# A change to a kernel

A Trainium2 kernel in raw Bass. Each change is traced through the code before it is run; then its result is given, and at the end why.

## The inputs

From the reference program:

~~~python
D_MODEL = 1024
BATCH = 1
SEQ = 2048
DEPTH = 1
GRID_W = 64
CTX_LEN = 256
D_MIX = D_MODEL
D_CONF = D_MIX // 4
D_SC = D_MIX // 4
GLA_HEADS = 4
GLA_DK = D_MIX // 4 // GLA_HEADS
GLA_DV = D_MIX // 2 // GLA_HEADS
GLA_RANK = 16
GLA_TAU = 16.0
GLA_CHUNK = 32
CONF_K = 31
SC_K = 3
N_EXPERTS = 16
EC_FACTOR = 2
D_EXPERT = D_MODEL
EPS = 1e-6
CONF_IN = 2 * D_CONF
GLA_QK = GLA_HEADS * GLA_DK
GLA_V = GLA_HEADS * GLA_DV
SC_IN = 3 * D_SC
OFF_Q = CONF_IN
OFF_K = OFF_Q + GLA_QK
OFF_V = OFF_K + GLA_QK
OFF_AF = OFF_V + GLA_V
OFF_AB = OFF_AF + GLA_RANK
OFF_R = OFF_AB + GLA_RANK
OFF_SC = OFF_R + GLA_V
D_IN = OFF_SC + SC_IN
SPLITS = [OFF_Q, OFF_K, OFF_V, OFF_AF, OFF_AB, OFF_R, OFF_SC]
kernel_name = 'hybrid_conformer_gla_shortconv_ec_moe_dit'
_drawn_inputs = setup_inputs
def setup_inputs(seed: int = 0) -> dict:
    key = jax.random.key(seed)
    ks = jax.random.split(key, 32)
    f32 = jnp.float32
    nrm = lambda k, shape, scale: jax.random.normal(k, shape, f32) * scale
    L = DEPTH
    return {
        'x': nrm(ks[0], (BATCH, SEQ, D_MODEL), 1.0),
        'c': nrm(ks[1], (BATCH, D_MODEL), 1.0),
        'ctx': nrm(ks[2], (BATCH, CTX_LEN, D_MODEL), 1.0),
        'c_ctx': nrm(ks[3], (D_MODEL,), 1.0),
        'ada_w': nrm(ks[4], (L, D_MODEL, 6 * D_MODEL), 0.5 * D_MODEL ** -0.5),
        'ada_b': nrm(ks[5], (L, 6 * D_MODEL), 0.02),
        'norm1_w': 1.0 + nrm(ks[6], (L, D_MODEL), 0.02),
        'norm2_w': 1.0 + nrm(ks[7], (L, D_MODEL), 0.02),
        'w_in': nrm(ks[8], (L, D_MODEL, D_IN), D_MODEL ** -0.5),
        'conf_dw_w': nrm(ks[9], (L, CONF_K, D_CONF), CONF_K ** -0.5),
        'conf_dw_b': nrm(ks[10], (L, D_CONF), 0.02),
        'conf_ln_w': 1.0 + nrm(ks[11], (L, D_CONF), 0.02),
        'conf_ln_b': nrm(ks[12], (L, D_CONF), 0.02),
        'gla_wa_f': nrm(ks[13], (L, GLA_RANK, GLA_QK), GLA_RANK ** -0.5),
        'gla_ba_f': nrm(ks[14], (L, GLA_QK), 0.02),
        'gla_wa_b': nrm(ks[15], (L, GLA_RANK, GLA_QK), GLA_RANK ** -0.5),
        'gla_ba_b': nrm(ks[16], (L, GLA_QK), 0.02),
        'gla_gn_w': 1.0 + nrm(ks[17], (L, GLA_V), 0.02),
        'sc_w': nrm(ks[18], (L, SC_K, D_SC), SC_K ** -0.5),
        'sc_b': nrm(ks[19], (L, D_SC), 0.02),
        'w_out': nrm(ks[20], (L, D_MIX, D_MODEL), D_MIX ** -0.5),
        'router_w': nrm(ks[21], (L, D_MODEL, N_EXPERTS), D_MODEL ** -0.5),
        'exp_w1': nrm(ks[22], (L, N_EXPERTS, D_MODEL, D_EXPERT), D_MODEL ** -0.5),
        'exp_w3': nrm(ks[23], (L, N_EXPERTS, D_MODEL, D_EXPERT), D_MODEL ** -0.5),
        'exp_w2': nrm(ks[24], (L, N_EXPERTS, D_EXPERT, D_MODEL), D_EXPERT ** -0.5),
        'final_norm_w': 1.0 + nrm(ks[25], (D_MODEL,), 0.02),
    }
def setup_inputs(seed=0):
    import zlib
    import numpy as np
    out = dict(_drawn_inputs(seed))
    spreads = {}
    factors = {'ctx': 6.679,
     'c_ctx': 8.0,
     'norm1_w': 6.098,
     'norm2_w': 23.129,
     'conf_dw_b': 64.0,
     'conf_ln_w': 200.0,
     'conf_ln_b': 200.0,
     'gla_wa_f': 3.759,
     'gla_ba_f': 64.0,
     'gla_wa_b': 2.969,
     'gla_ba_b': 64.0,
     'gla_gn_w': 64.0,
     'sc_b': 64.0,
     'final_norm_w': 22.204}
    for name, (base, spread) in spreads.items():
        noise = np.random.default_rng([zlib.crc32(name.encode()), seed]).standard_normal(out[name].shape)
        drawn = base * np.exp(spread * noise) if base else spread * noise
        out[name] = __import__('jax').numpy.asarray(drawn.astype(out[name].dtype))
    for name, factor in factors.items():
        out[name] = (out[name] * factor).astype(out[name].dtype)
    return out
~~~

## The kernel

This version passes the check below. Parts that the changes do not touch are left out, as marked.

~~~python
import math
from contextlib import ExitStack
import concourse.bass as bass
from concourse import mybir
F32 = mybir.dt.float32
F32R = mybir.dt.float32r
BF16 = mybir.dt.bfloat16
F16 = mybir.dt.float16
I32 = mybir.dt.int32
U32 = mybir.dt.uint32
ALU = mybir.AluOpType
ACT = mybir.ActivationFunctionType
AX = mybir.AxisListType
P = 128
D = 1024
KD = D // P
# ... lines 17 to 19 left out
NT = L // P
# ... lines 21 to 34 left out
NE = 16
# ... lines 36 to 59 left out
def rsqrt(nc, link, y, x, t):
    link(nc.vector.tensor_scalar(y.bitcast(I32), x.bitcast(I32), 1, None, ALU.logical_shift_right))
    link(nc.vector.tensor_scalar(y.bitcast(I32), y.bitcast(I32), -1.0, float(0x5F3759DF), ALU.mult, ALU.add))
    for _ in range(3):
        link(nc.vector.tensor_tensor(t, y, y, ALU.mult))
        link(nc.vector.scalar_tensor_tensor(t, t, -0.5, x, ALU.mult, ALU.mult))
        link(nc.vector.scalar_tensor_tensor(y, t, 1.5, y, ALU.add, ALU.mult))
def phase_project(nc, v, sem, block, low, top, tail):
# ... lines 68 to 144 left out
    with ExitStack() as st:
# ... lines 146 to 186 left out
        bank, (zb, bvk, bu, bsf, bsb) = v.bank[0:NBANK], v.bank[NBANK:8]
        tpb = [zb, bvk, bu, bsf]
        S = {n: sem("b_" + n) for n in (
# ... lines 190 to 192 left out
            "logits_ready", "head_exps", "head_products", "v_turned",
# ... lines 194 to 209 left out
      "k_read": (S["k_read"], NJ), "o_read": (S["o_read"], 4 * HEADS),
                  "logits_ready": (S["logits_ready"], NJ)}
# ... lines 212 to 216 left out
        def wait(eng, s, value):
            if value > 0:
                eng.wait_ge(S[s], value)
# ... lines 220 to 261 left out
        def back_step(dve, g, k):
# ... lines 263 to 265 left out
            nc.vector.scalar_tensor_tensor(v.state[g][B, c, :], v.state[g][B, c + 1, :], v.pair_decay[B, g, c:c + 1],
                                           v.state[g][B, c, :], ALU.mult, ALU.add).then_inc(backward[g], 1)
        @block.sync
        def _(sp):
# ... lines 270 to 275 left out
            def gate_weights(h):
                if h >= 2:
                    sp.wait_ge(S["logits_ready"], 5 * (h - 1))
# ... lines 279 to 284 left out
            def part_loads(j):
# ... lines 286 to 296 left out
                wait(sp, "logits_ready", j)
# ... lines 298 to 401 left out
        def _(pool):
# ... lines 403 to 414 left out
            pool.memset(v.ident[:, :], 0.0).then_inc(S["constants_set"], 1)
# ... lines 416 to 419 left out
            pool.affine_select(out=v.ident[:, :], in_=v.ident[:, :], compare_op=ALU.not_equal, fill=1.0,
# ... lines 421 to 443 left out
        def _(act):
            def split(i):
# ... lines 446 to 449 left out
                nc.scalar.activation(weights_of(i)[0][:, :, 0:m], raw_of(i)[:, :, 0:m], ACT.Copy).then_inc(S["w_hi_ready"], 1)
            def evict(u):
# ... lines 452 to 457 left out
                if kind == "g":
                    wait(act, "tap_added", CONF_K * g_tiles.index(i))
                    nc.scalar.activation(zbuf[:, n * NB:(n + 1) * NB], src, ACT.Copy).then_inc(S["act_read"], 1)
# ... lines 461 to 467 left out
                nc.scalar.activation(stage[slot_of[u]][0:m, 0:w], src,
                                     ACT.Silu if kind == "r" else ACT.Copy).then_inc(S["act_read"], 1)
            def logs(j):
                w = span(j)[1]
                act.wait_ge(S["logits_ready"], j + 1)
# ... lines 473 to 479 left out
            def value_rows(j):
# ... lines 481 to 484 left out
                nc.scalar.activation(vtok[:, 0:np_, :], bvk[:, 0:np_ * P], ACT.Copy).then_inc(S["v_read"], 1)
# ... lines 486 to 510 left out
            def key_rows(j):
# ... lines 512 to 514 left out
                nc.scalar.activation(ktok[:, 0:np_, :], bvk[:, 0:np_ * P], ACT.Copy).then_inc(S["k_read"], 1)
            def early_scores(j):
# ... lines 517 to 519 left out
                nc.scalar.activation(pt[:, :, :], bsf[:, :].rearrange("p (j i) -> p j i", i=P), ACT.Copy
                                     ).then_inc(S["early_copied"], 1)
            def update(j):
# ... lines 523 to 525 left out
                nc.scalar.activation(ust[B, 0:np_, :], bu[B, 0:np_ * P], ACT.Copy).then_inc(S["u_read"], 1)
            def outputs(j):
# ... lines 528 to 530 left out
                nc.scalar.activation(ost[:, :], bsf[:, :], ACT.Copy).then_inc(S["o_read"], 1)
# ... lines 532 to 543 left out
            def normal(i):
                act.wait_ge(S["roots_ready"], i // 2 + 1)
                nc.scalar.activation(xb[i % NX][:, :], xb[i % NX][:, :], ACT.Copy, scale=rst[:, i:i + 1]
# ... lines 547 to 607 left out
        def _(dve):
# ... lines 609 to 622 left out
            def deferred(d):
# ... lines 624 to 636 left out
                nc.vector.scalar_tensor_tensor(to, xb[d % 5][:, :], col, to, ALU.mult, ALU.add).then_inc(S["piece_added"], 1)
# ... lines 638 to 640 left out
            def rows():
                dve.wait_ge(S["rows_loaded"], 48)
                dve.wait_ge(S["mods_turned"], 1)
                nc.vector.tensor_tensor(m16[:, :], bsf[0:16, 0:P], a16[:, :], ALU.add).then_inc(S["rows_ready"], 1)
                nc.vector.tensor_tensor(m8, bsf[0:8, P:2 * P], a8, ALU.add).then_inc(S["rows_link"], 1)
                dve.wait_ge(S["rows_link"], 1)
                nc.vector.scalar_tensor_tensor(m8, m8, 1.0, n8, ALU.add, ALU.mult).then_inc(S["rows_ready"], 1)
            def masks(j):
# ... lines 649 to 654 left out
                nc.vector.scalar_tensor_tensor(pt[:, :, :], v.ident[:, :].unsqueeze(1).to_broadcast(wide), 1.0, pt[:, :, :],
                                               ALU.add, ALU.mult).then_inc(S["masked"], 1)
            def decays(j):
# ... lines 658 to 665 left out
                nc.vector.tensor_tensor_scan(bs[F, 0:w], begin[F, 0:w], ke[F, 0:w], 0.0, ALU.mult, ALU.add)
                nc.vector.tensor_tensor_scan(bs[B, 0:w][:, ::-1], begin[B, 0:w], ke[B, 0:w][:, ::-1], 0.0,
                                             ALU.mult, ALU.add).then_inc(S["head_products"], 1)
# ... lines 669 to 679 left out
                nc.vector.tensor_tensor(gsum[:, 0:np_], end2[:, :, 0], end2[:, :, 1], ALU.add).then_inc(S["head_products"], 1)
# ... lines 681 to 711 left out
            def forward(j):
# ... lines 713 to 718 left out
                for t in range(nf):
# ... lines 720 to 722 left out
                    else:
                        of = t - 1 if t else (1 if c0 == 2 else 3)
                        nc.vector.scalar_tensor_tensor(ust[F, t, :], ust[F, of, :], v.pair_decay[F, h, c0 + t:c0 + t + 1],
                                                       bu[F, t * P:(t + 1) * P], ALU.mult, ALU.add
                                                       ).then_inc(S["forward_ready"], 1)
            def tap(ch, k):
# ... lines 729 to 732 left out
                if k == 0:
                    dve.wait_ge(S["z_ready"], 4 * (ch + 1))
                    wait(dve, "conv_stored", 16 * ch)
                    nc.vector.tensor_scalar(acc[:, :], zbuf[:, :], wcol, v.vcol[:, R_DWB + ch:R_DWB + ch + 1],
                                            ALU.mult, ALU.add).then_inc(S["tap_added"], 1)
# ... lines 738 to 740 left out
                nc.vector.scalar_tensor_tensor(a3[:, :, lo:hi], z3[:, :, lo + s:hi + s], wcol,
                                               a3[:, :, lo:hi], ALU.mult, ALU.add).then_inc(S["tap_added"], 1)
# ... lines 743 to 756 left out
            link(nc.vector.tensor_scalar(st2, st1, 1.0, None, ALU.add))
# ... lines 758 to 764 left out
            for g in range(4):
                nc.vector.tensor_copy(pick2[32 * g:32 * g + 32, :], v.ident[32 * g:32 * g + 32, 32 * g:32 * g + 2]
# ... lines 767 to 775 left out
            link(nc.vector.tensor_tensor(modt, bvk[:, 0:32].rearrange("p (j s) -> p s j", s=2),
                                         v.vcol[:, R_AB:R_AB + 16].unsqueeze(1).to_broadcast([P, 2, 16]), ALU.add))
            link(nc.vector.tensor_copy(v.shift1[:, :, :], modt[:, :, 0:8]))
            nc.vector.scalar_tensor_tensor(v.scale1[:, :, :], modt[:, :, 8:16], 1.0,
                                           v.vcol[:, R_N1:R_N1 + 8].unsqueeze(1).to_broadcast([P, 2, 8]),
                                           ALU.add, ALU.mult).then_inc(S["mod_ready"], 1)
# ... lines 782 to 825 left out
        def _(pe):
# ... lines 827 to 842 left out
            def turn_rows(n):
# ... lines 844 to 847 left out
                for t, i in enumerate(groups[g]):
                    last = nc.tensor.transpose(tpb[n % 4][:, t * P:(t + 1) * P], xb[i % NX][:, k * P:(k + 1) * P],
                                               v.ident[:, :])
# ... lines 851 to 879 left out
            def logits(j):
# ... lines 881 to 886 left out
                nc.tensor.matmul(zb[:, 0:w], wab[:, h % 2, :], af[:, 0:w], start=True, stop=True
                                 ).then_inc(S["logits_ready"], 1)
            def turn(src, j, signal):
                for t in range(span(j)[1] // P):
                    last = nc.tensor.transpose(bvk[:, t * P:(t + 1) * P], src[:, t * P:(t + 1) * P], v.ident[:, :])
# ... lines 892 to 927 left out
            nc.tensor.transpose(bu[:, 0:2 * KD], crow, v.ident[0:2 * KD, 0:2 * KD]).then_inc(S["c_turned"], 1)
# ... lines 929 to 935 left out
            nc.tensor.transpose(zb[:, 0:NVR], vrow[0:NVR, :], v.ident[0:NVR, 0:NVR]).then_inc(S["vectors_turned"], 1)
# ... lines 937 to 939 left out
            for u in range(NSLOT):
                if u in (17, 19, 21):
                    sum_pieces((u - 17) // 2)
                if u == 22:
                    pe.wait_ge(S["mods_read"], 1)
                    nc.tensor.transpose(bsf[0:16, 0:P], mcol[:, 0:16], v.ident[:, :])
                    nc.tensor.transpose(bsf[0:8, P:2 * P], mcol[:, 16:24], v.ident[:, :]).then_inc(S["mods_turned"], 1)
# ... lines 947 to 968 left out
def tail_stage(nc, v, sem, low, high):
    NBK, TILES = L // NB, NB // P
    HALF = D // 2
    NQ = 2 * NT
# ... lines 973 to 976 left out
        def take(name, shape, dt=F32):
            tile = nc.alloc_sbuf_tensor_at(name, shape, dt, offset=at[0])
            at[0] += -(-math.prod(shape[1:]) * 4 // 32) * 32
            return tile
        return take, at
    if True:
        AREA = KD * NB * 4
        def area(n, part):
            return place(low + (4 * part + n) * AREA)[0]
        cat = [area(0, i)(f"cat{i}", [P, KD, NB]) for i in range(2)]
        take = area(0, 1)
        sr_first, scu_first = [take(f"srf{i}", [P, NB]) for i in range(2)], take("scuf", [P, 3, NB + 2])
        wo_hi, wo_lo = ([area(1 + i, part)(f"{n}{i}", [P, 4, D], F32R) for i in range(2)]
                        for part, n in enumerate(("wo_hi", "wo_lo")))
        raw = [area(1 + i, 1)(f"wo_raw{i}", [P, 4, D]) for i in range(2)]
        take = area(3, 0)
        ct_hi = [take(f"ct_hi{i}", [P, KD, P], F32R) for i in range(2)]
        ct_lo = [take(f"ct_lo{i}", [P, KD, P], F32R) for i in range(2)]
        take = area(3, 1)
        mb, h2t = take("mb", [P, 3, D]), take("h2t", [P, KD, P])
        take, at = place(high + HEADS * (L // P + 2) * DV * 4)
        qp = [take(f"qp{i}", [P, NB]) for i in range(2)]
        sq, rs = [take(f"sq{i}", [P, NB]) for i in range(2)], [take(f"rs{i}", [P, NB]) for i in range(2)]
        ones = take("ones", [P, P])
        sr = [take(f"sr{i}", [P, NB]) for i in range(2)]
        v.rows_at = at[0]
# ... lines 1003 to 1009 stand in the diff
        def gates_of(i):
            return (sr_first if i < HEADS else sr)[i % 2]
        def short_of(m):
            return scu_first if m < 2 else scu
        by, (bt, bl, bm, bi, bn) = v.bank[0:3], v.bank[3:8]
        S = {n: sem("d_" + n) for n in (
            "ones_set", "conv_loaded", "query_loaded0", "query_loaded1", "query_ahead0", "query_ahead1", "gate_loaded0", "gate_loaded1", "short_loaded",
            "w_loaded0", "w_loaded1", "w_hi_ready", "w_lo_ready",
            "mean_ready", "centred", "squares_ready", "squares_summed", "log_ready", "root_ready", "scaled",
            "inter_ready", "added", "gated", "silu_ready", "short_product", "short_link", "short_ready",
# ... lines 1020 to 1026 stand in the diff
        def norm_bank(i):
            return bl if i < HEADS and i % 2 else bn
        def query_of(i):
            return sr[i % 2] if i in (2, 3) else qp[i % 2]
        def query_sem(i):
            return S[f"query_ahead{i % 2}"] if i in (2, 3) else S[f"query_loaded{i % 2}"]
        def done(eng, *names):
            for n in names:
                eng.wait_ge(*v.done[n])
        def stages_done(eng, r):
            for s, n in v.stage_done[r]:
                eng.wait_ge(s, n)
        def wait(eng, s, value):
            if value > 0:
                eng.wait_ge(S[s], value)
        def mixing(q):
            n, k = q // 8 + 1, q % 8
            return [(n, k)] if n < NBK else []
        def block_in(sp, n):
            if n >= 2:
                sp.wait_ge(S["cat_lo_ready"], TILES * (n - 1))
            if n == 1:
                sp.wait_ge(S["gated"], HEADS)
                sp.wait_ge(S["short_ready"], 2)
            wait(sp, "centred", n)
            for ch in range(2):
# ... lines 1053 to 1075 left out
                r = OFF_SC + j * DCONF + ch * P
                sp.dma_start(short_of(m)[:, j, to:to + hi - lo], v.uT[r:r + P, LC + lo:LC + hi]
                             ).then_inc(S["short_loaded"], 16)
        def sync_ahead(sp, r):
            if r == 2:
                done(sp, "area2")
                block_in(sp, 0)
                for i in range(HEADS):
                    query_in(sp, i)
                stages_done(sp, 2)
                gate_in(sp, 0)
                gate_in(sp, 1)
            if r == 4:
                stages_done(sp, 4)
                short_in(sp, 0)
            if r == 5:
                short_in(sp, 1)
            if r == 7:
                gate_in(sp, 2)
                gate_in(sp, 3)
        def sync_body(sp):
            done(sp, "multiplied", "rows_stored")
            block_in(sp, 1)
            sp.dma_start(mb[:, :, :], v.modrows.rearrange("(j n) -> j n", n=D).partition_broadcast(P)
                         ).then_inc(S["mods_loaded"], 16)
            query_in(sp, HEADS)
# ... lines 1102 to 1108 stand in the diff
                    query_in(sp, HEADS * n + 1)
                short_in(sp, 2 * n)
                gate_in(sp, HEADS * n)
                gate_in(sp, HEADS * n + 1)
                if n > 1:
                    block_in(sp, n)
                query_in(sp, HEADS * n + 2)
                short_in(sp, 2 * n + 1)
                query_in(sp, HEADS * n + 3)
                gate_in(sp, HEADS * n + 2)
                gate_in(sp, HEADS * n + 3)
            sp.wait_ge(S["recycled"], 1)
            sp.wait_ge(S["gated"], HEADS * NBK)
            v.route.gate_loads(sp)
            sp.wait_ge(S["y_ready"], NQ)
            v.route.first_expert(sp)
            sp.wait_ge(S["aff_ready"], NT)
            v.route.weights_out(sp)
        def pool_ahead(pool, r):
            if r == 0:
                done(pool, "logits_ready")
                pool.memset(ones[:, :], 1.0).then_inc(S["ones_set"], 1)
            if r in (4, 6):
                done(pool, f"area{r}")
                i = r // 2 - 2
                pool.dma_start(raw[i][:, :, :], v.w_out[0, 4 * i * P:4 * (i + 1) * P, :].rearrange("(k p) n -> p k n", p=P)
                               ).then_inc(S[f"w_loaded{i}"], 16)
        def pool_body(pool):
            def x_in(t):
                if t >= 2:
                    pool.wait_ge(S[f"x2_stored{t % 2}"], 16 * (t // 2))
                pool.dma_start(xt[t % 2][:, :], v.x[0, t * P:(t + 1) * P, :]).then_inc(S[f"x_loaded{t % 2}"], 16)
            def store(t):
                pool.wait_ge(S["x2_ready"], 2 * t + 2)
                pool.dma_start(v.x2d[t * P:(t + 1) * P, :], xt[t % 2][:, :]).then_inc(S[f"x2_stored{t % 2}"], 16)
                pool.wait_ge(S["h2_ready"], t + 1)
# ... lines 1145 to 1150 stand in the diff
                store(t)
                if t + 2 < NT:
                    x_in(t + 2)
                if t == 2:
                    pool.wait_ge(S["left"], 4)
                    v.recycle()
                    pool.sem_inc(S["recycled"], 1)
                if t == NT - 4:
                    pool.wait_ge(S["gated"], HEADS * NBK)
                    v.route.masks(pool)
                if t == NT - 3:
                    v.route.tables(pool)
            for i in range(2):
                pool.wait_ge(S[f"x2_stored{i}"], 8 * NT)
                pool.wait_ge(S[f"h2_stored{i}"], 8 * NT)
        def pe_mean(pe, n):
            pe.wait_ge(S["conv_loaded"], 32 * (n + 1))
            wait(pe, "log_ready", 5 * (n - 1) + 1)
            for ch in range(2):
                last = nc.tensor.matmul(bm[:, :], ones[:, :], cat[n % 2][:, ch, :], start=(ch == 0), stop=(ch == 1))
            last.then_inc(S["mean_ready"], 1)
        def pe_spread(pe, n):
            pe.wait_ge(S["centred"], n + 1)
            for ch in range(2):
                pe.wait_ge(S["squares_ready"], 6 * n + ch + 1)
# ... lines 1176 to 1212 left out
                pe_inter(pe, 2)
                pe_inter(pe, 3)
            if r in (5, 6):
                pe_norm(pe, 2 * (r - 5))
                pe_norm(pe, 2 * (r - 5) + 1)
        def tensor_body(pe):
            def multiply(q):
                t, half = divmod(q, 2)
                if half == 0:
                    pe.wait_ge(S["cat_lo_ready"], t + 1)
                wait(pe, "y_read", q - 2)
                c = slice(half * HALF, (half + 1) * HALF)
                for k in range(KD):
                    if t == 0:
                        pe.wait_ge(S["w_lo_ready"], k + 1)
                    last = mm3(nc, by[q % 3][:, :], ct_hi[t % 2][:, k, :], ct_lo[t % 2][:, k, :],
                               wo_hi[k // 4][:, k % 4, c], wo_lo[k // 4][:, k % 4, c], start=(k == 0), stop=(k == KD - 1))
                last.then_inc(S["y_ready"], 1)
            def turn(t, b):
                pe.wait_ge(S["h2_ready"], t + 1)
                apart = t == NT - 1 and b == 1
                if not apart:
                    wait(pe, "turn_read", 2 * t + b)
                for j in range(4):
                    k = 4 * b + j
# ... lines 1238 to 1263 stand in the diff
                    pe.wait_ge(S["recycled"], 1)
                    pe.wait_ge(S["gated"], HEADS * NBK)
                for _ in range({NQ - 1: 4, NQ: 1, NQ + 2: 3}.get(q, 0)):
                    v.route.gate(pe, n_gate)
                    n_gate += 1
            pe.wait_ge(S["aff_ready"], NT // 2)
            pe.wait_ge(S["y_read"], NQ - 2)
            v.route.turn_weights(pe, 0)
            for _ in range(4):
                v.route.gate(pe, n_gate)
                n_gate += 1
            pe.wait_ge(S["aff_ready"], NT)
            v.route.turn_weights(pe, 1)
            v.route.n_gate = n_gate
        def w_high(act, k):
            act.wait_ge(S[f"w_loaded{k // 4}"], 16)
            nc.scalar.activation(wo_hi[k // 4][:, k % 4, :], raw[k // 4][:, k % 4, :], ACT.Copy).then_inc(S["w_hi_ready"], 1)
        def act_square(act, n, s):
            wait(act, "squares_summed", 6 * n + s - 1)
            if s < 2:
                act.wait_ge(S["centred"], n + 1)
            else:
                act.wait_ge(S["added"], HEADS * n + s - 1)
            nc.scalar.activation(sq[s % 2][:, :], cat[n % 2][:, s, :], ACT.Square).then_inc(S["squares_ready"], 1)
        def act_root(act, n, r):
# ... lines 1289 to 1329 left out
                act_root(act, 0, 1)
                act_root(act, 0, 2)
                w_high(act, 3)
            if r == 7:
                act_root(act, 0, 3)
                act_root(act, 0, 4)
                w_high(act, 4)
        def scalar_body(act):
            def cat_hi(t):
                wait(act, "y_ready", 2 * (t - 1))
                if t % TILES == 0:
                    n = t // TILES
                    act.wait_ge(S["gated"], HEADS * (n + 1))
                    act.wait_ge(S["silu_ready"], 2 * (n + 1))
                    act.wait_ge(S["short_ready"], 2 * (n + 1))
                nc.scalar.activation(ct_hi[t % 2][:, :, :], cat[t // TILES % 2][:, :, cols(t)], ACT.Copy
                                     ).then_inc(S["cat_hi_ready"], 1)
            def row_root(t):
                c = slice(t, t + 1)
                act.wait_ge(S["x2_ready"], 2 * t + 2)
                nc.scalar.activation(h2[t % 2][:, :], xt[t % 2][:, :], ACT.Square, accum_out=ssq[:, c]
                                     ).then_inc(S["row_squares"], 1)
                act.wait_ge(S["row_squares"], t + 1)
                nc.scalar.activation(lns[:, c], ssq[:, c], ACT.Ln, bias=v.epsc[:, :], scale=1.0 / D
                                     ).then_inc(S["row_log"], 1)
                act.wait_ge(S["row_log"], t + 1)
# ... lines 1356 to 1365 stand in the diff
                                     accum_out=esum[:, t:t + 1]).then_inc(S["exp_ready"], 1)
            done(act, "multiplied")
            act.sem_inc(S["left"], 1)
            cat_hi(0)
# ... lines 1370 to 1383 stand in the diff
                    cat_hi((q + 1) // 2)
                if q == NQ - 6:
                    act.wait_ge(S["recycled"], 1)
                    act.wait_ge(S["gated"], HEADS * NBK)
                    v.route.wide_silu(act)
        def w_low(dve, k):
            dve.wait_ge(S["w_hi_ready"], k + 1)
            nc.vector.tensor_tensor(wo_lo[k // 4][:, k % 4, :], raw[k // 4][:, k % 4, :], wo_hi[k // 4][:, k % 4, :],
                                    ALU.subtract).then_inc(S["w_lo_ready"], 1)
        def dve_centre(dve, n):
            dve.wait_ge(S["mean_ready"], n + 1)
            z = cat[n % 2][:, 0:2, :]
            nc.vector.scalar_tensor_tensor(z, bm[:, :].unsqueeze(1).to_broadcast([P, 2, NB]), -1.0 / DCONF, z,
                                           ALU.mult, ALU.add).then_inc(S["centred"], 1)
        def dve_add(dve, i):
            n, h = divmod(i, HEADS)
            dve.wait_ge(S["inter_ready"], i + 1)
            dve.wait_ge(o_loaded[h], 16 * (n + 1))
            o = cat[n % 2][:, 2 + h, :]
            nc.vector.tensor_tensor(o, o, inter_bank(i)[:, :], ALU.add).then_inc(S["added"], 1)
        def dve_scale_conv(dve, n):
            dve.wait_ge(S["root_ready"], 5 * n + 1)
            z = cat[n % 2][:, 0:2, :]
            nc.vector.tensor_tensor(z, z, rs[5 * n % 2][:, :].unsqueeze(1).to_broadcast([P, 2, NB]), ALU.mult
                                    ).then_inc(S["scaled"], 1)
        def dve_gate(dve, i):
# ... lines 1410 to 1423 left out
        def dve_short(dve, m):
# ... lines 1425 to 1433 left out
            dve_short_link(dve, nc.vector.tensor_scalar(y, z[:, 1:NB + 1], w(1), v.vcol[:, R_SCB + ch:R_SCB + ch + 1],
                                               ALU.mult, ALU.add))
            dve_short_link(dve, nc.vector.scalar_tensor_tensor(y[:, lo:], z[:, lo:NB], w(0), y[:, lo:], ALU.mult, ALU.add))
            dve_short_link(dve, nc.vector.scalar_tensor_tensor(y[:, :hi - 2], z[:, 2:hi], w(2), y[:, :hi - 2],
                                                      ALU.mult, ALU.add))
# ... lines 1439 to 1477 left out
        def vector_body(dve):
# ... lines 1479 to 1482 left out
            def result(q):
# ... lines 1484 to 1487 left out
                    dve.wait_ge(S["mods_loaded"], 16)
                if half == 0 and t >= 2:
                    dve.wait_ge(S[f"h2_stored{t % 2}"], 16 * (t // 2))
                    dve.wait_ge(S["turned"], 2 * (t - 1))
                y = h2[t % 2][:, c]
                nc.vector.tensor_tensor(y, by[q % 3][:, :], mb[:, 0, c], ALU.mult).then_inc(S["y_read"], 1)
                dve.wait_ge(S["y_read"], q + 1)
                if half == 0:
                    dve.wait_ge(S[f"x_loaded{t % 2}"], 16 * (t // 2 + 1))
                nc.vector.tensor_tensor(xt[t % 2][:, c], xt[t % 2][:, c], y, ALU.add).then_inc(S["x2_ready"], 1)
            def normal(t):
                dve.wait_ge(S["row_root"], t + 1)
                nc.vector.scalar_tensor_tensor(h2[t % 2][:, :], xt[t % 2][:, :], rst[:, t:t + 1], mb[:, 2, :],
                                               ALU.mult, ALU.mult).then_inc(S["h2_link"], 1)
                dve.wait_ge(S["h2_link"], t + 1)
                nc.vector.tensor_tensor(h2[t % 2][:, :], h2[t % 2][:, :], mb[:, 1, :], ALU.add).then_inc(S["h2_ready"], 1)
            def soft_max(t):
                dve.wait_ge(S["logits_ready"], t + 1)
                nc.vector.tensor_reduce(nmax[:, t:t + 1], bl[:, 0:NE], AX.X, ALU.max, negate=True
                                        ).then_inc(S["max_ready"], 1)
            def normalise(t):
                dve.wait_ge(S["exp_ready"], t + 1)
                nc.vector.reciprocal(erec[:, t:t + 1], esum[:, t:t + 1]).then_inc(S["soft_link"], 1)
                dve.wait_ge(S["soft_link"], t + 1)
                nc.vector.tensor_scalar(v.aff[:, t, :], v.aff[:, t, :], erec[:, t:t + 1], None, ALU.mult
# ... lines 1513 to 1527 stand in the diff
                    normal((q - 2) // 2)
                if q % 2 and (q + 1) // 2 < NT:
                    cat_lo((q + 1) // 2)
                if q == NQ - 2:
                    dve.wait_ge(S["recycled"], 1)
                    v.route.same_masks(dve)
            dve.wait_ge(S["aff_ready"], NT)
        def emit(block):
            block.gpsimd(pool_body)
            block.sync(sync_body)
            block.tensor(tensor_body)
            block.scalar(scalar_body)
            block.vector(vector_body)
        t = Env()
        t.sync_ahead, t.pool_ahead, t.tensor_ahead, t.scalar_ahead, t.vector_ahead, t.emit = (
            sync_ahead, pool_ahead, tensor_ahead, scalar_ahead, vector_ahead, emit)
        return t
def route_stage(nc, v, sem, low, high):
    SUB = 16
    GE = 8
    FAR = 4096
    HALF_WAY = 24576.0
    ROUNDS, EXACT = 15, 11
    GATES = 2
    TD = 7
    def place(start):
        at = [start]
        def take(name, shape, dt=F32, size=4):
            tile = nc.alloc_sbuf_tensor_at(name, shape, dt, offset=at[0])
            at[0] += -(-math.prod(shape[1:]) * size // 32) * 32
            return tile
        return take, at
    if True:
        AREA = KD * NB * 4
        take, at = place(high)
# ... lines 1563 to 1567 left out
        onesb, before, far = (take(n, [P, P], BF16, 2) for n in ("onesb", "before", "far"))
        begin = take("r_begin", [P, NE, NT], BF16, 2)
# ... lines 1570 to 1576 left out
        take, at = place(v.short_at)
        afft, over, thr_wide = take("afft", [P, 2 * P]), take("over", [P, 3, 2 * P], BF16, 2), take("thr_wide", [P, P])
        above, eq, cum_above, cum_eq = (take(n, [P, NE, NT], BF16, 2) for n in ("above", "eq", "cum_above", "cum_eq"))
        assert at[0] <= v.short_at + 3 * (NB + 2) * 4
        take, at = place(low + 6 * AREA + 4096 * 1)
        hot_high, hot_low, hot_token = (take(n, [P, 2 * NT, SUB, GE], F16, 2) for n in ("hot_high", "hot_low", "hot_token"))
        slot_above, slot = take("slot_above", [P, NE, NT]), take("slot", [P, NE, NT])
        high16, low16 = take("high16", [P, NT, NE], F16, 2), take("low16", [P, NT, NE], F16, 2)
# ... lines 1585 to 1588 left out
        S = {n: sem("r_" + n) for n in (
            "apart_ready", "row_ready", "quarter_ready", "steps_made", "mask8_ready", "scan_set", "steps_set", "lanes_ready",
            "before_ready", "far_ready", "same_ready",
            "aff_turned", "aff_stored", "silu_ready", "bias_loaded", "parts_counted", "counts_summed", "thr_spread", "thr_turned",
            "masks_ready", "scans_ready", "above_ranked", "ties_ranked", "above_read", "hot_low_ready", "low_weighted",
            "tokens_placed", "hot_high_ready", "blocks_ready", "found_ready", "list_ready", "gate_ready",
# ... lines 1595 to 1600 left out
        def ranked(bank):
            return bank[:, 0:NT * NE].rearrange("p (e t) -> p e t", t=NT)
# ... lines 1603 to 1638 left out
        def wide_silu(act):
            nc.scalar.activation(silu_c[:, :, :], v.scol[:, :, 0:1].to_broadcast([P, KD, P]), ACT.Copy
                                 ).then_inc(S["silu_ready"], 1)
            nc.scalar.activation(far[:, :], v.ident[:, :], ACT.Copy, scale=float(-FAR)).then_inc(S["far_ready"], 1)
        def same_masks(dve):
            dve.wait_ge(S["apart_ready"], 1)
            nc.vector.tensor_scalar(apart8[:, :], apart[:, :], GE - 1, None, ALU.bitwise_and).then_inc(S["mask8_ready"], 1)
            nc.vector.tensor_scalar(apart[:, :], apart[:, :], NE - 1, None, ALU.bitwise_and).then_inc(S["mask8_ready"], 1)
# ... lines 1647 to 1652 left out
        def turn_weights(pe, i):
            nc.tensor.transpose((bthr, beq)[i][:, 0:P],
                                v.aff[:, 8 * i:8 * i + 8, :].rearrange("p t e -> p (t e)"), v.ident[:, :]
# ... lines 1656 to 1666 left out
        def emit(block):
            @block.tensor
            def _(pe):
                pe.wait_ge(S["same_ready"], 1)
                n_gate = route.n_gate
# ... lines 1672 to 1681 left out
                nc.tensor.transpose(bthr[:, 0:P], thr_wide[:, :], v.ident[:, :]).then_inc(S["thr_turned"], 1)
# ... lines 1683 to 1685 left out
                nc.tensor.matmul(babove[:, 0:NT * NE], before[:, :], above[:, :, :], start=True, stop=False)
                nc.tensor.matmul(babove[:, 0:NT * NE], far[:, :], above[:, :, :], start=False, stop=False)
                pe.wait_ge(S["masks_ready"], 2)
                nc.tensor.matmul(beq[:, 0:NT * NE], before[:, :], eq[:, :, :], start=True, stop=False)
                nc.tensor.matmul(beq[:, 0:NT * NE], far[:, :], eq[:, :, :], start=False, stop=False)
# ... lines 1691 to 1693 left out
                nc.tensor.matmul(beq[:, 0:NT * NE], onesb[:, :], cum_above[:, :, NT - 1:NT].to_broadcast([P, NE, NT]),
# ... lines 1695 to 1712 left out
                for s in range(2):
                    r = slice(s * 64, s * 64 + 64)
                    for b in range(SUB):
                        last = nc.tensor.matmul((btok, bcnt)[s][:, 0:NE].rearrange("p (g e) -> p g e", e=GE),
# ... lines 1717 to 1720 left out
            def _(act):
# ... lines 1722 to 1729 left out
                nc.scalar.activation(slot_above[:, :, :], ranked(babove), ACT.Copy).then_inc(S["above_read"], 1)
                act.wait_ge(S["steps_set"], 3)
                for t in range(TD, NT):
                    if t == TD or t % 4 == 0:
                        act.wait_ge(S["hot_low_ready"], t // 4 + 1)
                    nc.scalar.activation(hot_token[:, 2 * t:2 * t + 2, :, :], hot_low[:, 2 * t:2 * t + 2, :, :], ACT.Copy,
                                         scale=token[:, t:t + 1]).then_inc(S["tokens_placed"], 1)
            @block.vector
            def _(dve):
# ... lines 1739 to 1747 left out
                for i in range(ROUNDS):
                    tried = cand[:, :] if i else steps_of[:, 0, :]
                    dve.wait_ge(S["steps_made"], i + 2)
                    for j in range(3):
                        nc.vector.tensor_scalar(over[:, j, :], afft[:, :], tried[:, j + 1:j + 2].bitcast(F32), None,
                                                ALU.is_ge, ALU.add, accum_out=part_count[:, j:j + 1]
# ... lines 1754 to 1760 left out
                    if i < EXACT:
                        link(nc.vector.tensor_scalar(cand[:, :], base[:, :], inc[:, 0:1], None, ALU.add))
                    else:
                        link(nc.vector.tensor_scalar(step[:, :], inc[:, 0:1], 0.0, None, ALU.add))
# ... lines 1765 to 1767 left out
                least = bthr[:, 0:NE].unsqueeze(2).to_broadcast([P, NE, NT])
# ... lines 1769 to 1774 left out
                for i, (src, cum) in enumerate(((above, cum_above), (eq, cum_eq))):
                    dve.wait_ge(S["masks_ready"], i + 1)
                    nc.vector.tensor_tensor_scan(flat(cum[:, :, :]), flat(begin[:, :, :]), flat(src[:, :, :]), 0.0,
                                                 ALU.mult, ALU.add).then_inc(S["scans_ready"], 1)
# ... lines 1779 to 1782 left out
                link(nc.vector.tensor_scalar(high16[:, :, :], token_major, HALF_WAY - (SUB - 1) / 2, None, ALU.add))
                link(nc.vector.scalar_tensor_tensor(low16[:, :, :], token_major, HALF_WAY, high16[:, :, :],
                                                    ALU.add, ALU.subtract))
# ... lines 1786 to 1806 left out
                def gate_rows(i):
                    c = slice(i * 512, (i + 1) * 512)
                    return nc.vector.tensor_tensor(v.gate2[:, c], bgate[i][:, :], bias2[:, c], ALU.add)
                gate_rows(0)
                dve.wait_ge(S["list_ready"], 1)
                for s, bank in enumerate((btok, bcnt)):
                    nc.vector.tensor_scalar(v.gidx[s][:, :], bank[:, 0:1], 0.0, None, ALU.add
                                            ).then_inc(v.s_gather_index, 1)
                for s, bank in enumerate((btok, bcnt)):
                    nc.vector.tensor_copy(v.tok[:, :, s], bank[:, 0:NE])
                link(gate_rows(1))
        route = Env()
        route.gate_loads, route.first_expert, route.weights_out, route.masks, route.tables = (
            gate_loads, first_expert, weights_out, masks, tables)
        route.wide_silu, route.same_masks, route.turn_weights, route.gate, route.emit = (
            wide_silu, same_masks, turn_weights, gate, emit)
        return route
# ... lines 1824 to 1833 left out
def phase_experts(nc, v, sem, block, start):
    NI, NR = 24, 4
    FD = KD
    with ExitStack() as st:
# ... lines 1838 to 1855 left out
        gates = [sb(f"gates{i}", [P, NE]) for i in range(2)]
# ... lines 1857 to 1864 left out
        S = {n: sem("e_" + n) for n in (
            "w_hi_ready", "w_lo_ready", "item_multiplied", "silu_ready", "hidden_ready", "hidden_hi_ready",
            "hidden_lo_ready", "turned", "x_hi_ready", "x_lo_ready", "y_ready", "gathered0", "gathered1",
            "scattered0", "scattered1", "scatter_over", "gates_loaded0", "gates_loaded1", "scatter_index_ready",
            "pause_set", "carried", "weight_loaded", "squares_ready", "row_ready", "rows_stored", "sum_ready",
            "row_log_ready", "row_root_ready", "last_summed", "picked_ready", "picked_stored", "dve_link")}
# ... lines 1871 to 1874 left out
        def wait(eng, s, value):
            if not isinstance(value, int) or value > 0:
                eng.wait_ge(s, value)
# ... lines 1878 to 1893 left out
        def loop(eng, body):
            body(0, True, False)
            with eng.Fori(1, NE - 1) as e:
                body(e, False, False)
            body(NE - 1, False, True)
        if True:
            @block.sync
            def _(sp):
                with sp.Fori(1, NE) as e:
# ... lines 1903 to 1906 left out
                sp.wait_ge(S["scatter_over"], NE - 1)
                for g, (first, end) in enumerate(ROW_GROUPS):
                    if g:
                        sp.wait_ge(S["w_lo_ready"], (NE - 1) * NI + last_item[RAW_ORDER[g - 1]] + 1)
# ... lines 1911 to 1917 left out
            def _(pool):
                def carry(n):
                    wait(pool, S["carried"], n)
                    pool.tensor_tensor(pause[:, 1:2], pause[:, 0:1], pause[:, 0:1], ALU.add).then_inc(S["carried"], 1)
# ... lines 1922 to 1947 left out
                def scatter(s):
                    pool.indirect_dma_start(out=v.x2d, out_offset=bass.IndirectOffsetOnAxis(ap=sidx[s][:, :], axis=0),
                                            in_=yo[s][:, :], in_offset=None, compute_op=ALU.add
# ... lines 1951 to 1959 left out
                pool.wait_ge(S["x_lo_ready"], 4 * NE)
# ... lines 1961 to 1972 left out
            def _(pe):
                def turn(e, j):
# ... lines 1975 to 1978 left out
                    for k in range(4):
                        last = nc.tensor.transpose(bt[j % 2][:, k * P:(k + 1) * P],
                                                   xs[s][:, (k0 + k) * P:(k0 + k + 1) * P], v.ident[:, :])
# ... lines 1982 to 2027 left out
            def _(act):
                def split(e, n):
# ... lines 2030 to 2033 left out
                    nc.scalar.activation(item_dst(shi, n), item_src(n), ACT.Copy).then_inc(S["w_hi_ready"], 1)
# ... lines 2035 to 2037 left out
                def hid_hi(e, f):
                    act.wait_ge(S["hidden_ready"], e * FD + (f + 1))
                    nc.scalar.activation(ht_hi[:, f, :], hft[f % 2][:, :], ACT.Copy).then_inc(S["hidden_hi_ready"], 1)
                def tok_hi(e, j):
                    s, k0 = j // 2, 4 * (j % 2)
                    act.wait_ge(S["turned"], e * 4 + (j + 1))
                    nc.scalar.activation(xt_hi[:, k0:k0 + 4, s * P:(s + 1) * P],
                                         bt[j % 2][:, :].rearrange("p (k c) -> p k c", c=P), ACT.Copy
# ... lines 2046 to 2109 left out
            def _(dve):
# ... lines 2111 to 2129 left out
                def index(dst, e, s, signal):
                    nc.vector.tensor_scalar(dst[s][:, :], v.tok[:, :, s][:, bass.ds(e, 1)], 0.0, None, ALU.add
                                            ).then_inc(signal, 1)
                def roots(first, end):
                    c = slice(first, end)
                    dve.wait_ge(S["squares_ready"], end)
                    link(nc.vector.tensor_scalar(msq[:, c], ssq[:, c], 1.0 / D, EPS, ALU.mult, ALU.add))
# ... lines 2137 to 2145 left out
                def picked(s):
                    dve.wait_ge(S["last_summed"], s + 1)
                    dve.wait_ge(S["scatter_over"], NE - 1)
                    dve.wait_ge(S["gathered%d" % s], 16 * NE + 16)
                    dve.wait_ge(S["gates_loaded%d" % s], 16 * NE)
                    for half in range(2):
                        w = slice(half * 512, (half + 1) * 512)
                        nc.vector.scalar_tensor_tensor(yo[s][:, w], by[2 * s + half][:, :],
                                                       gates[s][:, NE - 1:NE], v.gate2[:, w],
                                                       ALU.mult, ALU.mult).then_inc(S["y_ready"], 1)
                    dve.wait_ge(S["y_ready"], 4 * (NE - 1) + 2 * s + 2)
                    nc.vector.tensor_tensor(yo[s][:, :], yo[s][:, :], xs[s][:, :], ALU.add).then_inc(S["sum_ready"], 1)
# ... lines 2158 to 2225 left out
def trunk_kernel(nc, v):
# ... lines 2227 to 2229 left out
    v.aff_rows = v.accT[0:NE, :].rearrange("a (b e) -> (a b) e", e=NE)
# ... lines 2231 to 2233 left out
    with ExitStack() as keep:
        sb, ps = alloc(nc, keep)
        v.ident = sb("ident", [P, P])
# ... lines 2237 to 2241 left out
        v.aff = sb("aff", [P, NT, NE])
        v.tok = sb("tok", [P, NE, 2])
        low = nc.sbuf_base
        with nc.Block() as block:
            with ExitStack() as hst:
# ... lines 2247 to 2257 left out
                def recycle():
# ... lines 2259 to 2261 left out
                    v.route = route_stage(nc, v, sem, low, high)
# ... lines 2263 to 2270 left out
                v.route.emit(block)
            phase_experts(nc, v, sem, block, low + D * 4 + len(RAW_ORDER) * KD * 512 * 4)
_INS = ['x', 'c', 'ctx', 'c_ctx', 'ada_w', 'ada_b', 'norm1_w', 'norm2_w', 'w_in', 'conf_dw_w', 'conf_dw_b',
        'conf_ln_w', 'conf_ln_b', 'gla_wa_f', 'gla_ba_f', 'gla_wa_b', 'gla_ba_b', 'gla_gn_w', 'sc_w', 'sc_b',
        'w_out', 'router_w', 'exp_w1', 'exp_w3', 'exp_w2', 'final_norm_w']
# ... lines 2276 to 2298 left out
~~~

## The check

Each version is built for the chip and then run in the instruction-level simulator with its race detector on. The run must end, and the outputs must be finite and agree with the reference within bounds. A version can fail by a data race, a semaphore race, a deadlock, NaN or inf, wrong values, a read of memory that it has not written, or a refusal by the build. The simulator fills memory that was never written with NaN and refuses most reads of bytes that still belong to an earlier tile.

## Change 1, to the kernel above

~~~diff
--- before.py
+++ after.py
@@ -1003,7 +1003,8 @@
         xt, h2 = [take(f"xt{i}", [P, D]) for i in range(2)], [take(f"h2{i}", [P, D]) for i in range(2)]
         v.short_at = at[0]
         scu = take("scu", [P, 3, NB + 2])
-        rw = take("rw", [P, KD, NE])
+        rw, sel = take("rw", [P, KD, 32]), take("sel", [P, NE])
+        pieces = take("pieces", [P, P])
         ssq, lns, rst = (take("o_" + n, [P, NT]) for n in ("ssq", "lns", "rst"))
         nmax, esum, erec = (take("o_" + n, [P, NT]) for n in ("nmax", "esum", "erec"))
         assert at[0] <= nc.sbuf_usable_end
@@ -1020,7 +1021,8 @@
             "mods_loaded", "router_loaded", "x_loaded0", "x_loaded1",
             "cat_hi_ready", "cat_lo_ready", "y_ready", "y_read", "x2_ready", "row_squares", "row_log", "row_root",
             "h2_link", "h2_ready", "x2_stored0", "x2_stored1", "h2_stored0", "h2_stored1", "turned", "turn_read",
-            "logits_ready", "max_ready", "exp_ready", "soft_link", "aff_ready", "left", "recycled")}
+            "logits_ready", "max_ready", "exp_ready", "soft_link", "aff_ready", "left", "recycled",
+            "router_cleared", "sel_ready", "pieces_ready", "pieces_read")}
         o_loaded = [sem(f"d_o{h}") for h in range(HEADS)]
         def inter_bank(i):
             return bt if i < HEADS and i % 2 else bi
@@ -1102,7 +1104,8 @@
             query_in(sp, HEADS + 1)
             stages_done(sp, 8)
             sp.sem_inc(S["left"], 1)
-            sp.dma_start(rw[:, :, :], v.router_w[0].rearrange("(k p) e -> p k e", p=P)).then_inc(S["router_loaded"], 16)
+            sp.wait_ge(S["router_cleared"], 1)
+            sp.dma_start(rw[:, :, 0:NE], v.router_w[0].rearrange("(k p) e -> p k e", p=P)).then_inc(S["router_loaded"], 16)
             for n in range(1, NBK):
                 if n > 1:
                     query_in(sp, HEADS * n)
@@ -1145,6 +1148,7 @@
                 pool.dma_start(v.h2d[t * P:(t + 1) * P, :], h2[t % 2][:, :]).then_inc(S[f"h2_stored{t % 2}"], 16)
             done(pool, "multiplied")
             stages_done(pool, 8)
+            pool.memset(rw[:, :, :], 0.0).then_inc(S["router_cleared"], 1)
             x_in(0)
             x_in(1)
             for t in range(NT):
@@ -1238,26 +1242,38 @@
                     last = nc.tensor.transpose((bi if apart else bt)[:, j * P:(j + 1) * P],
                                                h2[t % 2][:, k * P:(k + 1) * P], v.ident[:, :])
                 last.then_inc(S["turned"], 1)
-            def route(t):
+            def route_pieces(t):
                 pe.wait_ge(S["turn_read"], 2 * t + 2)
                 if t == 0:
                     pe.wait_ge(S["router_loaded"], 16)
                 wait(pe, "exp_ready", t)
                 for k in range(KD):
-                    last = nc.tensor.matmul(bl[:, 0:NE], h2t[:, k, :], rw[:, k, :], start=(k == 0), stop=(k == KD - 1))
-                last.then_inc(S["logits_ready"], 1)
+                    g = k % 4
+                    last = nc.tensor.matmul(bl[32 * g:32 * g + 32, P:2 * P], rw[:, k, :], h2t[:, k, :],
+                                            start=(k < 4), stop=(k >= 4))
+                last.then_inc(S["pieces_ready"], 1)
+            def route_sum(t):
+                if t == 0:
+                    pe.wait_ge(S["sel_ready"], 1)
+                pe.wait_ge(S["pieces_read"], t + 1)
+                nc.tensor.matmul(bl[:, 0:NE], pieces[:, :], sel[:, :], start=True, stop=True
+                                 ).then_inc(S["logits_ready"], 1)
             done(pe, "act_read", "z_ready", "a_ready")
             pe.sem_inc(S["left"], 1)
             n_gate = 0
             for q in range(NQ + 6):
                 if q < NQ:
                     multiply(q)
+                if q % 2 == 0 and q < NQ and 0 <= (q - 6) // 2 < NT:
+                    route_sum((q - 6) // 2)
                 if q % 2 and 0 <= (q - 5) // 2 < NT:
-                    route((q - 5) // 2)
+                    route_pieces((q - 5) // 2)
                 if q % 2 and 0 <= (q - 3) // 2 < NT:
                     turn((q - 3) // 2, 0)
                 if q % 2 == 0 and 0 <= (q - 4) // 2 < NT:
                     turn((q - 4) // 2, 1)
+                if q % 2 == 0 and q >= NQ and 0 <= (q - 6) // 2 < NT:
+                    route_sum((q - 6) // 2)
                 for n, k in mixing(q):
                     pe_mix(pe, n, k)
                 if q == NQ - 1:
@@ -1356,10 +1372,14 @@
                 nc.scalar.activation(rst[:, c], lns[:, c], ACT.Exp, scale=-0.5).then_inc(S["row_root"], 1)
             def turned(t, b):
                 act.wait_ge(S["turned"], 2 * t + b + 1)
-                wait(act, "logits_ready", t)
+                wait(act, "pieces_ready", t)
                 apart = t == NT - 1 and b == 1
                 nc.scalar.activation(h2t[:, 4 * b:4 * b + 4, :], (bi if apart else bt)[:, :].rearrange(
                     "p (k c) -> p k c", c=P), ACT.Copy).then_inc(S["turn_read"], 1)
+            def copy_pieces(t):
+                act.wait_ge(S["pieces_ready"], t + 1)
+                wait(act, "logits_ready", t)
+                nc.scalar.activation(pieces[:, :], bl[:, P:2 * P], ACT.Copy).then_inc(S["pieces_read"], 1)
             def expo(t):
                 act.wait_ge(S["max_ready"], t + 1)
                 nc.scalar.activation(v.aff[:, t, :], bl[:, 0:NE], ACT.Exp, bias=nmax[:, t:t + 1],
@@ -1370,14 +1390,16 @@
             for k in range(5, 8):
                 w_high(act, k)
             for q in range(NQ + 7):
+                if q % 2 == 0 and 0 <= (q - 6) // 2 < NT:
+                    copy_pieces((q - 6) // 2)
                 if q % 2 == 0 and 0 <= (q - 2) // 2 < NT:
                     row_root((q - 2) // 2)
                 if q % 2 == 0 and 0 <= (q - 4) // 2 < NT:
                     turned((q - 4) // 2, 0)
                 if q % 2 and 0 <= (q - 5) // 2 < NT:
                     turned((q - 5) // 2, 1)
-                if q % 2 == 0 and 0 <= (q - 6) // 2 < NT:
-                    expo((q - 6) // 2)
+                if q % 2 and 0 <= (q - 7) // 2 < NT:
+                    expo((q - 7) // 2)
                 for n, k in mixing(q):
                     act_mix(act, n, k)
                 if q % 2 == 1 and (q + 1) // 2 < NT:
@@ -1513,15 +1535,17 @@
                                         ).then_inc(S["aff_ready"], 1)
             dve.sem_inc(S["left"], 1)
             cat_lo(0)
+            nc.vector.tensor_reduce(sel[:, :], v.ident[:, :].rearrange("p (g c) -> p c g", c=32)[:, 0:NE, :], AX.X, ALU.add
+                                    ).then_inc(S["sel_ready"], 1)
             for k in range(5, 8):
                 w_low(dve, k)
             for q in range(NQ + 8):
                 if 0 <= q - 1 < NQ:
                     result(q - 1)
-                if q % 2 == 0 and 0 <= (q - 6) // 2 < NT:
-                    soft_max((q - 6) // 2)
                 if q % 2 and 0 <= (q - 7) // 2 < NT:
-                    normalise((q - 7) // 2)
+                    soft_max((q - 7) // 2)
+                if q % 2 == 0 and 0 <= (q - 8) // 2 < NT:
+                    normalise((q - 8) // 2)
                 for n, k in mixing(q):
                     dve_mix(dve, n, k)
                 if q % 2 == 0 and 0 <= (q - 2) // 2 < NT:
~~~

### Trace

1. The hunks, in order.
- Allocation: `rw` goes from [P,8,16] to [P,8,32]; `sel` [P,16] and `pieces` [P,128] are new; `ssq` to `erec` move up.
- Semaphores: `router_cleared`, `sel_ready`, `pieces_ready`, `pieces_read` are new.
- SP: waits for `router_cleared`, then loads `rw[:, :, 0:NE]`.
- Pool: memset of `rw` after `stages_done(pool, 8)`.
- PE: `route` is split into `route_pieces` (bank `bl`, columns 128:256, four quadrants) and `route_sum` (`bl[:, 0:NE]`).
- ACT: `turned` now waits on `pieces_ready`; `copy_pieces` is new; `expo` moves to odd q, index (q-7)//2.
- DVE: one reduce writes `sel`; `soft_max` moves to odd q and `normalise` to even q.

2. Space. Growth is 512 (`rw`) + 64 (`sel`) + 512 (`pieces`) = 1088 bytes. The printed part, taking `high` as eight areas above `low`, is 131072 + 36864 (states) + 16896 (`qp`, `sq`, `rs`, `ones`, `sr`) + 16384 (`xt`, `h2`) + 6176 (`scu`) + 1024 + 64 + 512 + 384 = 209376. `ident`, `aff` and `tok` add 512 + 1024 + 128, giving 211040. The Trainium skill's SBUF page gives about 208 KiB, so about 1,800 bytes remain for the tensors in the left-out lines 2237 to 2241. `v.vcol` with at most 128 columns takes 512, and `scale1` and `shift1` take 128 together. The total cannot be completed: it looks tight but feasible, and `high` itself is not printed.

3. Arithmetic. For k=0..3, g=k and start is True; for k=4..7, g=k-4 and stop is True. Quadrant g receives k=g and k=g+4. Does the start in quadrant 1 clear quadrant 0's bits? The Trainium skill's PSUM page says `first_mm` clears the bank only over the quadrants written, and each output covers exactly one quadrant of 32 partitions. The groups stay apart. Each output is rw[:,k,:].T @ h2t[:,k,:]: partition 32g+e, column token.

4. `sel[p,c]` sums `ident[p, 32g+c]` over g, which is 1 when p%32 == c, for c<16. `route_sum` gives out[token,e] = the sum over g of pieces[32g+e, token], the whole logit. Rows 32g+16 to 32g+31 meet zero rows of `sel`; would NaN there spoil the sum? The Pool memset zeroes all 32 columns before the DMA fills 0:16, so those pieces are 0. Everything is fp32, so only the rounding order changes.

5. Legality. Stationary K=128, M=32; moving N=128; output starts at 0/32/64/96, the allowed column tile positions. All tiles use the same row tile, so the warning about different row tiles in one bank does not apply. ACT and DVE touch PSUM here; Pool touches only `rw` in SBUF. The second matmul has K=128, M=128, N=16.

6. `rw` ordering. Pool memset, `router_cleared` 1, SP waits 1, DMA, `router_loaded` 16, PE at t=0 waits 16. Pool waits for `multiplied` and stages 8 first. Could SP and Pool wait for each other? SP raises `left` before its new wait; Pool's memset precedes its later wait for `left` 4. No cycle.

7. Bank `bl`, t=0. PE q=5: `route_pieces(0)` waits `turn_read` 2. ACT q=6: `copy_pieces(0)` waits `pieces_ready` 1, raises `pieces_read` 1. PE q=6: `route_sum(0)` waits that, raises `logits_ready` 1. DVE q=7: `soft_max(0)`. ACT q=7: `expo(0)`. PE q=7: `route_pieces(1)` waits `turn_read` 4 and `exp_ready` 1. So no engine reads `bl` while PE writes it, and the ACT copy of t=1 comes after DVE's max of t=0. Columns 0:16 are safe for the same reason.

8. SBUF reuse. `turned(t, 0)` overwrites `h2t` after `pieces_ready` t, the last reader being `route_pieces(t-1)`. `copy_pieces(t)` overwrites `pieces` after `logits_ready` t, which `route_sum(t-1)` raises. Both close.

9. Deadlock, middle trip. PE q=8: multiply(8), `route_sum(1)` needs ACT q=8 `copy_pieces(1)`, which needs PE q=7 and `logits_ready` 1 from q=6. `turn(2,1)` needs `turn_read` 5, ACT q=8 `turned(2,0)`, which follows `row_root(3)`, needing DVE q=8 `result(7)` and hence PE q=7. PE q=9 `route_pieces(2)` needs ACT q=9 `turned(2,1)` and `expo(1)`; that needs DVE q=9 `soft_max(1)`, behind `result(8)`, which needs `y_ready` 9 and `turned` 6, both PE q=8. All of these stand before the q=9 mix items, and `cat_hi` stands after. No cycle.

10. Deadlock, tail (NT=16, NQ=32). PE q=34: `turn(15,1)` into `bi`, then `route_sum(14)`. q=35: `route_pieces(15)` needs `turn_read` 32 and `exp_ready` 15, both ACT q=35, with DVE q=35 `soft_max(14)`. q=36: `route_sum(15)`, inside range(38). ACT q=37 `expo(15)`, inside 39. DVE q=37 `soft_max(15)`, q=38 `normalise(15)`, inside 40. `aff_ready` reaches 16. The gate calls at q=31, 32, 34 write banks that are not printed; `bl` was already live past them in the old order.

11. First writes into the moved region. `xt` is loaded by Pool after `stages_done(pool, 8)`; `ssq` and `lns` follow `x2_ready`, which follows `x_loaded`; `nmax` and `esum` follow those. `pieces` follows `pieces_ready`, hence the same chain. `sel` does not: DVE writes it after `cat_lo(0)`, and the printed chain from there includes `cat_hi(0)` behind `done(act, "multiplied")`, `gated`, `silu_ready` and `short_ready`. None of these is stages 8. Could an output stage of the projection lie under `sel` with its store DMA still reading? If so, that would be a race. The positions of the stage tiles are left out. `sel` begins 16384 + 6176 + 1024 = 23584 bytes past `v.rows_at`, beyond the 23456 bytes the old tail used there. The waits that `cat_lo(0)` makes are also left out. This stays open, not shown.

12. `sel` against its readers: the reduce carries `sel_ready`, PE waits 1 at t=0, and it is never rewritten. `v.ident` was set long before by Pool and read by DVE in the projection. DVE waits for nothing from PE there. Four more semaphores: the total cannot be formed from the printed lists.

13. Weighing. Arithmetic, bank use, counts and loop ranges all close. The riskiest new access is DVE's write of `sel`, with no printed wait for stages 8; it is a fault only if a stage tile lies that far up. Next comes the space assert, with under 2 KiB left for unprinted tensors. The riskiest bank access, `route_pieces` into `bl`, is closed by `wait(pe, "exp_ready", t)` and by `pe.wait_ge(S["pieces_read"], t + 1)` in the preceding sum. The forecast is a pass, with a race on `sel` as the main alternative.

Verdict before the run: it passes the check (chance of passing: 70 in 100).

### Result

The version passed the check. It also gave the right result on a Trainium2 chip.

## Why change 1 passed

A near version failed with a data race:

~~~text
PsumBankConflict: PSUM bank conflict (core 0): DVE READ(bank4) and the earlier PE WRITE(bank4) both use PSUM bank 4, partitions 0-31, and nothing orders them: the earlier instruction is PE instruction #3582 and engine DVE is only synchronized with PE instructions through #3553.
Prior Instruction I-8671 :  PE Matmult out=[dt.float32@bank4_set+128:[[512, 32], [1, 128]]] in=[dt.float32@h2t_66_set+512:[[1024, 128], [1, 128]], dt.float32@rw_81_set+128:[[256, 128], [1, 32]]] start_tensor_calc=False stop_tensor_calc=True tile_size=(128, 32) tile_position=(0, 0) 
[cut]
~~~

From that version to this one:

~~~diff
--- before.py
+++ after.py
@@ -1247,4 +1247,5 @@
                 if t == 0:
                     pe.wait_ge(S["router_loaded"], 16)
+                wait(pe, "exp_ready", t)
                 for k in range(KD):
                     g = k % 4
@@ -1256,5 +1257,4 @@
                     pe.wait_ge(S["sel_ready"], 1)
                 pe.wait_ge(S["pieces_read"], t + 1)
-                wait(pe, "exp_ready", t)
                 nc.tensor.matmul(bl[:, 0:NE], pieces[:, :], sel[:, :], start=True, stop=True
                                  ).then_inc(S["logits_ready"], 1)
~~~

The easiest place to break is bank 4. `by, (bt, bl, bm, bi, bn) = v.bank[0:3], v.bank[3:8]` makes `bl` bank 4, and it now holds both the logits (columns 0:16) and the pieces (columns 128:256). The skill's PSUM page sets the deciding rule: two engines must not touch one bank and quadrant at once, even at disjoint columns.

`wait(pe, "exp_ready", t)` stands before the first matmul of `route_pieces(t)`. `expo(t-1)` raises that count after `act.wait_ge(S["max_ready"], t + 1)`, taken at t-1. DVE's reduce and ACT's exponential have therefore both finished reading `bl`. Before the sum, `pieces_read` orders ACT's copy.

The near version waited only in `route_sum`, after the pieces. Its message names PE's write at `bank4_set+128` with `rw_81_set+128`. At 32 columns per k that is k = 4, g = 0, partitions 0-31. The unordered DVE read is likely `soft_max` of the tile before, since the message does not print it. The unchanged kernel was protected by the same wait, placed before the only write group of `route`.

The trace in hindsight. The forecast was right. Step 7 decided it, tracing `exp_ready` 1 before `route_pieces(1)`; step 13 quoted that wait but ranked `sel` as the riskier access. The recount gives 1088 bytes of growth, 211040 in the listed sum, about 1,800 left, and offsets 23584 against 23456. Step 2 rested on a guessed `high` and a guessed size for `vcol`; the build accepting the kernel settles the fit. Step 11 rested on left-out stage positions and waits; the simulator found no race on `sel`, which settles that doubt for the checker only. Step 12's semaphore total is settled by the build. Step 10 did not see the gate banks, and the checked run ended without a conflict there.

To carry over. When a matmul gains a second region in a PSUM bank already in use, check that every other engine's reads of that bank and quadrant are waited for before the first write to either region, not only before the overwrite of the same columns.
